# A change to a kernel

A Trainium2 kernel in Tile for eight cores. Each change is traced through the code before it is run; then its result is given, and at the end why.

## The reference

~~~python
import math
import jax, jax.numpy as jnp
from jax import lax
import numpy as np
D_MODEL = 2048
BATCH = 1
SEQ = 256
DEPTH = 1
CHUNK = 64
EPS = 1e-6
ATTN_WIDTH = D_MODEL // 2
HEAD_DIM = 64
N_Q_HEADS = ATTN_WIDTH // HEAD_DIM
N_KV_HEADS = max(1, N_Q_HEADS // 8)
Q_PER_KV = N_Q_HEADS // N_KV_HEADS
WINDOW = 128
WINDOW_CHUNKS = max(1, WINDOW // CHUNK)
KEY_BLOCK = WINDOW_CHUNKS * CHUNK
RET_WIDTH = D_MODEL - ATTN_WIDTH
RET_HEAD_DIM = 256
N_RET_HEADS = RET_WIDTH // RET_HEAD_DIM
D_FF = 4 * D_MODEL
KV_WIDTH = N_KV_HEADS * HEAD_DIM
IN_COLS = ATTN_WIDTH + 2 * KV_WIDTH + 4 * RET_WIDTH
N_MOD = 6
kernel_name = "hybrid_swa_sink_retention_block"
def _alibi_slopes(n_heads):
    return np.array([2.0 ** (-8.0 * (h + 1) / n_heads) for h in range(n_heads)], dtype=np.float32)
def _retention_log_gammas(n_heads):
    return np.log(1.0 - 2.0 ** (-5.0 - np.arange(n_heads, dtype=np.float64))).astype(np.float32)
def rmsnorm(x, g):
    xf = x.astype(jnp.float32)
    y = xf * lax.rsqrt(jnp.mean(xf * xf, axis=-1, keepdims=True) + EPS)
    return (y * g.astype(jnp.float32)).astype(x.dtype)
def modulate(h, shift, scale):
    return h * (1.0 + scale[:, None, :]) + shift[:, None, :]
def _band(t, n_chunks):
    parts = []
    for w in range(WINDOW_CHUNKS - 1, -1, -1):
        shifted = jnp.pad(t, ((0, 0), (w, 0), (0, 0), (0, 0), (0, 0)))[:, :n_chunks]
        parts.append(shifted)
    return jnp.concatenate(parts, axis=2)
def sliding_window_attention(q, k, v, sinks):
    b, t = q.shape[0], q.shape[1]
    n_chunks = t // CHUNK
    qc = q.reshape(b, n_chunks, CHUNK, N_KV_HEADS, Q_PER_KV, HEAD_DIM)
    kb = _band(k.reshape(b, n_chunks, CHUNK, N_KV_HEADS, HEAD_DIM), n_chunks)
    vb = _band(v.reshape(b, n_chunks, CHUNK, N_KV_HEADS, HEAD_DIM), n_chunks)
    scores = jnp.einsum('bcqhgd,bckhd->bchgqk', qc, kb).astype(jnp.float32) * (HEAD_DIM ** -0.5)
    q_pos = (WINDOW_CHUNKS - 1) * CHUNK + np.arange(CHUNK)
    k_pos = np.arange(KEY_BLOCK)
    dist = jnp.asarray(np.abs(q_pos[:, None] - k_pos[None, :]).astype(np.float32))
    slopes = jnp.asarray(_alibi_slopes(N_Q_HEADS)).reshape(N_KV_HEADS, Q_PER_KV)
    scores = scores - slopes[:, :, None, None] * dist
    key_chunk = jnp.arange(n_chunks)[:, None] - (WINDOW_CHUNKS - 1) + jnp.asarray(k_pos // CHUNK)[None, :]
    valid = (key_chunk >= 0)[None, :, None, None, None, :]
    scores = jnp.where(valid, scores, jnp.float32(-1e30))
    s = sinks.astype(jnp.float32).reshape(N_KV_HEADS, Q_PER_KV)[None, None, :, :, None, None]
    m = jnp.maximum(jnp.max(scores, axis=-1, keepdims=True), s)
    p = jnp.exp(scores - m)
    probs = p / (jnp.sum(p, axis=-1, keepdims=True) + jnp.exp(s - m))
    out = jnp.einsum('bchgqk,bckhd->bcqhgd', probs.astype(v.dtype), vb)
    return out.reshape(b, t, N_Q_HEADS * HEAD_DIM)
def retention(q, k, v):
    b, t = q.shape[0], q.shape[1]
    n_chunks = t // CHUNK
    f32 = jnp.float32
    def to_chunks(a):
        return a.astype(f32).reshape(b, n_chunks, CHUNK, N_RET_HEADS, RET_HEAD_DIM).transpose(1, 0, 3, 2, 4)
    qc, kc, vc = to_chunks(q), to_chunks(k) * (RET_HEAD_DIM ** -0.5), to_chunks(v)
    log_g = jnp.asarray(_retention_log_gammas(N_RET_HEADS))
    idx = jnp.arange(CHUNK, dtype=f32)
    intra_decay = jnp.exp(log_g[:, None, None] * jnp.abs(idx[:, None] - idx[None, :]))
    cross_decay = jnp.exp(log_g[:, None] * (idx + 1.0))
    state_decay = jnp.exp(log_g[:, None] * (CHUNK - 1.0 - idx))
    chunk_decay = jnp.exp(log_g * CHUNK)
    def step(state, xs):
        qi, ki, vi = xs
        a = jnp.einsum('bhqd,bhkd->bhqk', qi, ki) * intra_decay[None]
        o = jnp.einsum('bhqk,bhkv->bhqv', a, vi)
        o = o + jnp.einsum('bhqd,bhdv->bhqv', qi, state) * cross_decay[None, :, :, None]
        state = state * chunk_decay[None, :, None, None] + jnp.einsum(
            'bhkd,bhkv->bhdv', ki * state_decay[None, :, :, None], vi)
        return state, o
    s0 = jnp.zeros((b, N_RET_HEADS, RET_HEAD_DIM, RET_HEAD_DIM), f32)
    _, outs = lax.scan(step, s0, (qc, kc, vc))
    return outs.transpose(1, 0, 3, 2, 4).reshape(b, t, N_RET_HEADS, RET_HEAD_DIM)
def head_group_norm(y, g):
    mu = jnp.mean(y, axis=-1, keepdims=True)
    var = jnp.mean(jnp.square(y - mu), axis=-1, keepdims=True)
    yn = (y - mu) * lax.rsqrt(var + EPS)
    return yn.reshape(y.shape[0], y.shape[1], -1) * g.astype(jnp.float32)
def setup_float32(seed: int = 0) -> dict:
    key = jax.random.key(0)
    ks = jax.random.split(key, 16)
    f32 = jnp.float32
    nrm = lambda k, shape, s: jax.random.normal(k, shape, f32) * s
    return {
        "x": nrm(ks[0], (BATCH, SEQ, D_MODEL), 1.0),
        "c": nrm(ks[1], (BATCH, D_MODEL), 1.0),
        "w_ada": nrm(ks[2], (DEPTH, D_MODEL, N_MOD * D_MODEL), 0.5 * D_MODEL ** -0.5),
        "b_ada": nrm(ks[3], (DEPTH, N_MOD * D_MODEL), 0.01),
        "g_mix": 1.0 + nrm(ks[4], (DEPTH, D_MODEL), 0.02),
        "w_in": nrm(ks[5], (DEPTH, D_MODEL, IN_COLS), D_MODEL ** -0.5),
        "beta_attn": 1.0 + nrm(ks[6], (DEPTH, ATTN_WIDTH), 0.02),
        "sinks": nrm(ks[7], (DEPTH, N_Q_HEADS), 1.0),
        "g_ret": 1.0 + nrm(ks[8], (DEPTH, RET_WIDTH), 0.02),
        "w_out": nrm(ks[9], (DEPTH, D_MODEL, D_MODEL), D_MODEL ** -0.5),
        "g_ffn": 1.0 + nrm(ks[10], (DEPTH, D_MODEL), 0.02),
        "w1": nrm(ks[11], (DEPTH, D_MODEL, D_FF), D_MODEL ** -0.5),
        "w2": nrm(ks[12], (DEPTH, D_FF, D_MODEL), D_FF ** -0.5),
        "g_final": 1.0 + nrm(ks[13], (D_MODEL,), 0.02),
    }
def reference_float32(x, c, w_ada, b_ada, g_mix, w_in, beta_attn, sinks, g_ret, w_out, g_ffn, w1, w2, g_final):
    b, t, _ = x.shape
    for layer in range(DEPTH):
        mod = c @ w_ada[layer] + b_ada[layer]
        sh1, sc1, gt1, sh2, sc2, gt2 = jnp.split(mod, N_MOD, axis=-1)
        h = modulate(rmsnorm(x, g_mix[layer]), sh1, sc1)
        proj = h @ w_in[layer]
        cuts = np.cumsum([ATTN_WIDTH, KV_WIDTH, KV_WIDTH, RET_WIDTH, RET_WIDTH, RET_WIDTH])
        qa, ka, va, qr, kr, vr, gr = jnp.split(proj, cuts, axis=-1)
        ya = sliding_window_attention(
            qa.reshape(b, t, N_Q_HEADS, HEAD_DIM),
            ka.reshape(b, t, N_KV_HEADS, HEAD_DIM),
            va.reshape(b, t, N_KV_HEADS, HEAD_DIM),
            sinks[layer]) * beta_attn[layer]
        yr = retention(qr.reshape(b, t, N_RET_HEADS, RET_HEAD_DIM),
                       kr.reshape(b, t, N_RET_HEADS, RET_HEAD_DIM),
                       vr.reshape(b, t, N_RET_HEADS, RET_HEAD_DIM))
        yr = (jax.nn.silu(gr.astype(jnp.float32)) * head_group_norm(yr, g_ret[layer])).astype(x.dtype)
        y = jnp.concatenate([ya.astype(x.dtype), yr], axis=-1) @ w_out[layer]
        x = x + gt1[:, None, :] * y
        h2 = modulate(rmsnorm(x, g_ffn[layer]), sh2, sc2)
        f = jnp.square(jax.nn.relu(h2 @ w1[layer])) @ w2[layer]
        x = x + gt2[:, None, :] * f
    return rmsnorm(x, g_final)
_drawn_inputs = setup_float32
def setup_float32(seed=0):
    import zlib
    import numpy as np
    out = dict(_drawn_inputs(seed))
    spreads = {}
    factors = {'b_ada': 2.878,
     'g_mix': 5.408,
     'beta_attn': 25.723,
     'sinks': 8.0,
     'g_ret': 38.336,
     'g_ffn': 18.901,
     'g_final': 7.88}
    for name, (base, spread) in spreads.items():
        noise = np.random.default_rng([zlib.crc32(name.encode()), seed]).standard_normal(out[name].shape)
        drawn = base * np.exp(spread * noise) if base else spread * noise
        out[name] = __import__('jax').numpy.asarray(drawn.astype(out[name].dtype))
    for name, factor in factors.items():
        out[name] = (out[name] * factor).astype(out[name].dtype)
    return out
def setup_inputs():
    return {k: jnp.asarray(v).astype(jnp.bfloat16) for k, v in setup_float32(0).items()}
def reference(**inputs):
    out = reference_float32(**{k: v.astype(jnp.float32) for k, v in inputs.items()})
    return jax.tree.map(lambda v: v.astype(jnp.bfloat16), out)
~~~

## The kernel

This version passes the check below.

~~~python
import numpy as np
import ml_dtypes
import concourse.bass as bass
from concourse import mybir
from concourse.kernels.custom_comms.operand import DstId, remote_transfer
from concourse.libnrt import PhysicalAddress
from concourse.replica_groups import get_dma_mask_from_physical, logical_to_physical_core_id
BF = mybir.dt.bfloat16
F32 = mybir.dt.float32
ALU = mybir.AluOpType
ACTF = mybir.ActivationFunctionType
AX = mybir.AxisListType
CORES = ("core_a", "core_b", "hbm")
EPS = 1e-6
def input_shard_spec():
    return {
        "w_out": (None, None, CORES),
        "w1": (None, None, CORES),
        "w2": (None, CORES, None),
        "g_ffn": (None, CORES),
        "g_final": (CORES,),
    }
def _slopes():
    slopes = np.array([2.0 ** (-8.0 * (h + 1) / 16) for h in range(16)], dtype=np.float32)
    return -np.repeat(slopes.reshape(8, 2), 64, axis=1).reshape(8, 128, 1)
def _decay():
    log_g = np.log(1.0 - 2.0 ** (-5.0 - np.arange(4, dtype=np.float64))).astype(np.float32)
    k = np.arange(256)[:, None]
    q = np.arange(256)[None, :]
    out = np.zeros((8, 128, 2, 128), np.float32)
    for r in range(8):
        h, p = r // 2, r % 2
        m = np.exp(log_g[h].astype(np.float64) * np.abs(q - k)) * (k // 64 <= q // 64) / 16.0
        m = m[:, 128 * p:128 * p + 128]
        out[r] = m.reshape(2, 128, 128).transpose(1, 0, 2)
    return out.astype(ml_dtypes.bfloat16)
def kernel(tc, ins, outs):
    nc = tc.nc
    slope_d = nc.inline_tensor(_slopes(), "slope_tab")
    decay_d = nc.inline_tensor(_decay(), "decay_tab")
    ident_d = nc.inline_tensor(np.eye(128, dtype=ml_dtypes.bfloat16), "ident_tab")
    x, w_ada, w_in = ins["x"], ins["w_ada"], ins["w_in"]
    out = outs[0]
    with tc.sbuf_pool(name="sb", bufs=1) as sb, tc.psum_pool(name="ps", bufs=7) as ps, tc.manual_schedule():
        def T(shape, dt, name):
            return sb.tile(shape, dt, name=name)
        def bank(dt=F32):
            return ps.tile([128, 512 if dt == F32 else 1024], dt, name="bank", tag="bank")
        def peer(arm, rank):
            phys = logical_to_physical_core_id(arm.logical - arm.logical % 8 + rank, arm.node_id_4)
            return PhysicalAddress.from_phys(phys, node_id=arm.node_id_4), get_dma_mask_from_physical(int(arm) % 128, phys)
        def arms():
            for arm in tc.SwitchCoreId([mybir.EngineType.Pool], n=256):
                yield arm, arm.logical % 8
        scratch = ps.tile([128, 512], F32, name="scratch", tag="scratch", bufs=1)
        V, S, G, P = nc.vector, nc.scalar, nc.gpsimd, nc.tensor
        S.preload_act_table_set("natural_log_exp_and_others")
        epsc = T([128, 1], F32, "epsc")
        V.memset(epsc[:], EPS)
        def rsqrt(dst, src, scale):
            S.activation(dst, src, ACTF.Ln, bias=epsc[0:dst.shape[0], :], scale=scale)
            S.activation(dst, dst, ACTF.Exp, scale=-0.5)
        busy = T([128, 512], BF, "busy")
        V.memset(busy[:], 0.0)
        def warm(n, cols=512):
            for _ in range(n):
                P.matmul(scratch[:, 0:cols], busy[:, 0:128], busy[:, 0:cols], start=True, stop=True)
        modr = T([128, 8, 2, 2], F32, "modr")
        d1 = T([128, 12, 128], BF, "d1")
        d2 = T([128, 3, 256], F32, "d2")
        ya = T([128, 8, 256], BF, "ya")
        yr = T([128, 8, 2, 128], BF, "yr")
        uu = T([128, 8, 2, 258], BF, "uu")
        ssr = T([8, 2, 256], BF, "ssr")
        fr0 = [T([128, 8, 128], BF, f"fr0{h}") for h in range(2)]
        fr1a = T([128, 8, 128], BF, "fr1a")
        fr1c = T([128, 8, 64], BF, "fr1c")
        fr1b = T([128, 8, 64], BF, "fr1b")
        fin = [T([128, 8, 132], F32, f"fin{t}") for t in range(2)]
        xs = T([128, 2, 2048], BF, "xs")
        ad1 = sb.tile([128, 16, 2, 256], BF, name="ad1", tag="tA")
        wi = sb.tile([128, 3, 16, 256], BF, name="wi", tag="tB")
        wo = T([128, 16, 256], BF, "wo")
        ad2a = sb.tile([128, 2, 16, 256], BF, name="ad2a", tag="tC")
        ad2b = T([128, 2, 16, 256], BF, "ad2b")
        w1 = T([128, 16, 1024], BF, "w1s")
        with tc.collective(
            replica_groups=[list(range(8))],
            shared_outs=[t[:] for t in (modr, d1, d2, ya, yr, uu, ssr, fr0[0], fr0[1], fr1a, fr1c, fr1b, fin[0], fin[1])],
            sems=17,
        ) as cc:
            sems = list(cc.sems)
            queue = []
            def hold(name, *insts):
                for i_ in insts:
                    tc.add_manual_dep(named[name], i_.ins.name, mybir.DependencyInfo(mybir.DependencyClass.Sync, mybir.DependencyReason.DATA))
            named = {}
            def load(name, dst, src, depth=4):
                ins = nc.sync.dma_start(out=dst, in_=src).ins
                if len(queue) >= depth:
                    tc.add_manual_dep(ins, queue[-depth].name, mybir.DependencyInfo(mybir.DependencyClass.Sync, mybir.DependencyReason.DATA))
                if name not in ("gretb", "decay", "xo"):
                    queue.append(ins)
                named[name] = ins
            for t in range(2):
                load(f"x{t}", xs[:, t, :], x[0, 128 * t:128 * t + 128, :])
            allp = nc.partition_id()
            pid = apid = gpid = allp
            par, hd, ghd = pid % 2, pid // 2, pid // 2
            wa = w_ada[0].rearrange("(k p) (m c) -> p k m c", p=128, m=6)
            for v in (1, 0):
                for kk in range(4):
                    load(f"ad1{v}{kk}", ad1[:, 4 * kk:4 * kk + 4, v, :], wa[:, 4 * kk:4 * kk + 4, v, bass.ds(pid * 256, 256)])
            wv = w_in[0].rearrange("(k p) c -> p k c", p=128)
            offs = [1280 + par * 2048 + hd * 256, 2304 + par * 2048 + hd * 256, par * 1024 + hd * (1 - par) * 256]
            def load_wi(b):
                for kk in range(4):
                    load(f"wi{b}{kk}", wi[:, b, 4 * kk:4 * kk + 4, :], wv[:, 4 * kk:4 * kk + 4, bass.ds(offs[b], 256)])
            alibi = T([128, 448], F32, "alibi")
            decay = T([128, 2, 128], BF, "decay")
            pick = T([128, 128], F32, "pick")
            nsl = T([128, 1], F32, "nsl")
            xo = T([128, 2, 256], BF, "xo")
            gretb = T([128, 256], BF, "gretb")
            load_wi(2)
            load_wi(0)
            load_wi(1)
            wov = ins["w_out"][0].rearrange("(k p) c -> p k c", p=128)
            for kk in range(4):
                load(f"wo{kk}", wo[:, 4 * kk:4 * kk + 4, :], wov[:, 4 * kk:4 * kk + 4, :])
            load("gretb", gretb[:], ins["g_ret"][0:1, bass.ds(hd * 256, 256)].broadcast_to([128, 256]))
            load("decay", decay[:], decay_d[:, :, :, :].rearrange("r p a b -> r p (a b)")[bass.ds(pid, 1)].rearrange("r p (a b) -> (r p) a b", a=2))
            def load_ada(i):
                m = (2, 4, 3, 5)[i]
                for kk in range(4):
                    load(f"ad2{i}{kk}", (ad2a, ad2b)[i // 2][:, i % 2, 4 * kk:4 * kk + 4, :], wa[:, 4 * kk:4 * kk + 4, m, bass.ds(pid * 256, 256)])
            for i in range(3):
                load_ada(i)
            w1v = ins["w1"][0].rearrange("(r j p) c -> p j r c", j=2, p=128)
            w1j = w1[:].rearrange("p (r j) c -> p j r c", j=2)
            for i in range(4):
                for kk in range(4):
                    j, h = kk // 2, kk % 2
                    load(f"w1{i}{kk}", w1j[:, j, 4 * h:4 * h + 4, 256 * i:256 * i + 256], w1v[:, j, 4 * h:4 * h + 4, 256 * i:256 * i + 256])
            rows = T([48, 128], BF, "rows")
            rows2 = T([16, 128], BF, "rows2")
            ident32 = T([128, 128], F32, "ident32")
            ident = T([128, 128], BF, "ident")
            bt = ins["b_ada"][0].rearrange("(m r q) -> m r q", m=6, r=8)
            V.memset(rows[:], 0.0)
            V.memset(rows2[:], 0.0)
            S.dma_start(out=rows[0:16, :], in_=ins["c"][0].rearrange("(k p) -> k p", p=128))
            S.dma_start(out=ident[:], in_=ident_d[:, :])
            for m in range(2):
                S.dma_start(out=rows[32 + 2 * m:34 + 2 * m, :], in_=bt[m, bass.ds(apid, 1), :].rearrange("r (j q) -> (r j) q", j=2))
            S.dma_start(out=rows[16:32, :], in_=ins["g_mix"][0].rearrange("(k p) -> k p", p=128))
            gfinb = T([128, 256], BF, "gfinb")
            sink = T([128, 1], BF, "sink")
            bias5 = T([128, 256], BF, "bias5")
            G.memset(bias5[:], 0.0)
            G.dma_start(out=bias5[0:1, :], in_=ins["b_ada"][0:1, bass.ds(gpid * 256 + 5 * 2048, 256)])
            for i, m in enumerate((2, 4, 3)):
                G.dma_start(out=rows2[2 * i:2 * i + 2, :], in_=bt[m, bass.ds(gpid, 1), :].rearrange("r (j q) -> (r j) q", j=2))
            G.tensor_copy(xo[:, 0, :], xs[:, 0, bass.ds(gpid * 256, 256)])
            G.dma_start(out=rows2[8:10, :], in_=ins["g_ffn"][0].rearrange("(j q) -> j q", j=2))
            G.dma_start(out=rows2[10:11, :], in_=ins["beta_attn"][0:1, bass.ds(gpid * 128, 128)])
            for s in range(2):
                G.dma_start(out=sink[64 * s:64 * s + 64, :], in_=ins["sinks"][0:1, bass.ds(gpid * 2 + s, 1)].broadcast_to([64, 1]))
            G.tensor_copy(xo[:, 1, :], xs[:, 1, bass.ds(gpid * 256, 256)])
            G.dma_start(out=nsl[:], in_=slope_d[:, :, :][bass.ds(gpid, 1)].rearrange("r p a -> (r p) a"))
            for s in range(2):
                for c0, n, base, step in ((0, 1, 0, 64), (64, 2, 64, -64), (192, 2, 0, 64), (320, 2, 64, -64)):
                    G.iota(alibi[64 * s:64 * s + 64, c0:c0 + 64 * n], [[step, n], [-1, 64]], base=base, channel_multiplier=1, allow_small_or_imprecise_dtypes=True)
            ss = T([128, 4], F32, "ss")
            rs1 = T([128, 2], F32, "rs1")
            xn = xs
            ht = T([128, 16, 256], BF, "ht")
            jvs = [ht[:, 8 * t:8 * t + 8, :].rearrange("p a b -> p (a b)") for t in range(2)]
            xt = [bank(BF) for _ in range(4)]
            def squares(t):
                jv = jvs[t]
                S.activation(jv[:, 0:1280], xs[:, t, 0:1280], ACTF.Square, accum_out=ss[:, 2 * t:2 * t + 1])
                V.scalar_tensor_tensor(jv[:, 1280:2048], xs[:, t, 1280:2048], 1.0, xs[:, t, 1280:2048], ALU.mult, ALU.mult, accum_out=ss[:, 2 * t + 1:2 * t + 2])
            def invrms(t):
                V.tensor_tensor(ss[:, 2 * t:2 * t + 1], ss[:, 2 * t:2 * t + 1], ss[:, 2 * t + 1:2 * t + 2], ALU.add)
                rsqrt(rs1[:, t:t + 1], ss[:, 2 * t:2 * t + 1], 1.0 / 2048)
            def flip(t, k0=0, k1=16):
                for k in range(k0, k1):
                    P.transpose(xt[k // 4][:, (k % 4) * 256 + 128 * t:(k % 4) * 256 + 128 * t + 128], xn[:, t, 128 * k:128 * k + 128], ident[:])
            squares(0)
            invrms(0)
            squares(1)
            V.tensor_copy(ident32[:], ident[:])
            V.tensor_scalar(xn[:, 0, :], xs[:, 0, :], rs1[:, 0:1], None, ALU.mult)
            rt = bank(BF)
            P.transpose(rt[:, 0:48], rows[:], ident[0:48, 0:48])
            colc = T([128, 48], BF, "colc")
            V.tensor_copy(colc[:], rt[:, 0:48])
            colf = T([128, 16], F32, "colf")
            V.tensor_copy(colf[:], rt[:, 0:16])
            flip(0)
            invrms(1)
            V.tensor_scalar(xn[:, 1, :], xs[:, 1, :], rs1[:, 1:2], None, ALU.mult)
            onesb = T([128, 128], BF, "onesb")
            V.memset(onesb[:], 1.0)
            for u in range(2):
                S.copy(pick[:, 64 * u:64 * u + 64], ident32[:, bass.ds(apid // 4 * 64, 64)])
            def gemv(dst, w, k0, k1, first, last):
                for k in range(k0, k1):
                    for j in range(2):
                        last_ = P.matmul(dst[:, j:j + 1], w[:, k, 128 * j:128 * j + 128], colc[:, k:k + 1], start=(first and k == k0 and j == 0), stop=(last and k == k1 - 1), skip_group_check=True)
                return last_
            mp = bank()
            def mod1(v, kk):
                return gemv(mp[:, 2 * v:2 * v + 2], ad1[:, :, v, :], 4 * kk, 4 * kk + 4, v == 1 and kk == 0, kk == 3)
            mod1(1, 0)
            mod1(1, 1)
            flip(1)
            mod1(1, 2)
            mod1(1, 3)
            mod1(0, 0)
            mod1(0, 1)
            mod1(0, 2)
            hold("wi23", mod1(0, 3))
            warm(4)
            S.activation(alibi[:], alibi[:], ACTF.Abs, scale=nsl[:])
            modc = T([128, 4], F32, "modc")
            V.tensor_tensor(modc[:], mp[:, 0:4], colc[:, 32:36], ALU.add)
            inc = cc.remote_dma_broadcast_einops(modr[:].rearrange("p r v j -> p r (v j)"), modc[:], remote_sem=sems[0], repeat="R p f -> S p R f")
            cc.wait_inc(sems[0], inc, acquire=[modr[:]])
            gsc = T([128, 8, 2], F32, "gsc")
            V.scalar_tensor_tensor(gsc[:], modr[:, :, 1, :], 1.0, colc[:, 16:32].rearrange("p (r j) -> p r j", j=2), ALU.add, ALU.mult)
            korder = [4 * (2 * a + c) + b for a in range(2) for b in range(4) for c in range(2)]
            for k in korder:
                src = xt[k // 4][:, (k % 4) * 256:(k % 4) * 256 + 256]
                sc_, sh_ = gsc[:, k // 2, k % 2:k % 2 + 1], modr[:, k // 2, 0, k % 2:k % 2 + 1]
                if k // 4 % 2:
                    S.activation(ht[:, k, :], src, ACTF.Identity, bias=sh_, scale=sc_)
                else:
                    V.tensor_scalar(ht[:, k, :], src, sc_, sh_, ALU.mult, ALU.add)
            s1 = sb.tile([128, 8, 128], BF, name="s1", tag="tE")
            s2 = sb.tile([128, 2, 256], F32, name="s2", tag="tD")
            def pair_send(sem, make):
                for arm, me in arms():
                    out_ = []
                    for e in range(2):
                        pa, mask = peer(arm, me - me % 2 + e)
                        dst, src = make(me % 2, e)
                        out_.append(remote_transfer(dst_ids=[DstId(rid=pa.rid, pnc=pa.pnc)], dma_engine_mask=mask & (0xFF if e == 0 else 0xFF00), remote_sem=sem.sem, src=src, dst=dst))
                    cc.remote_dma_fused(out_)
            def project(pj, b, k0, k1):
                for k in korder[k0:k1]:
                    for m in range(2):
                        last_ = P.matmul(pj[m][:, 0:256], wi[:, b, k, 128 * m:128 * m + 128], ht[:, k, :], start=(k == 0), stop=(k == 15))
                return last_
            def evac(pj, b):
                for d, eng in ((0, V.tensor_copy), (1, S.copy)):
                    eng(s1[:, 4 * b:4 * b + 4, :].rearrange("p (t d) f -> p t d f", d=2)[:, :, d], pj[d][:, 0:256].rearrange("p (t f) -> p t f", t=2))
            pj = [bank(), bank()]
            project(pj, 2, 0, 16)
            V.tensor_copy(s2[:, 0, :], pj[0][:, 0:256])
            S.copy(s2[:, 1, :], pj[1][:, 0:256])
            pair_send(sems[2], lambda q, e: (d2[:, 1:3, :], s2[:]) if q else (d2[:, 0, :], s2[:, e, :]))
            pj = [bank(), bank()]
            project(pj, 0, 0, 16)
            evac(pj, 0)
            pair_send(sems[1], lambda q, e: (d1[:, 8:12, :], s1[:, 0:4, :]) if q else (d1[:, 0:2, :], s1[:, 2 * e:2 * e + 2, :]))
            cc.wait_inc(sems[2], 16, acquire=[d2[:]])
            kp = bank()
            P.matmul(kp[:, 0:256], pick[:], d2[:, 1, :], start=True, stop=True)
            k2 = T([128, 256], F32, "k2")
            V.tensor_copy(k2[:], kp[:, 0:256])
            pieces = [(0, 0, 0, 64), (1, 64, 0, 128), (2, 192, 128, 64), (2, 256, 64, 64), (3, 320, 128, 128)]
            sp = bank()
            pj1 = [bank(), bank()]
            project(pj1, 1, 0, 4)
            for c, col, key, n in pieces:
                for a in range(2):
                    P.matmul(sp[64 * a:64 * a + 64, col:col + n], d2[64 * a:64 * a + 64, 0, 64 * c:64 * c + 64], k2[64 * a:64 * a + 64, key:key + n], start=True, stop=True)
            sc = T([128, 448], F32, "sc")
            V.scalar_tensor_tensor(sc[:], sp[:, 0:448], 0.125, alibi[:], ALU.mult, ALU.subtract)
            sinkf = T([128, 1], F32, "sinkf")
            V.tensor_copy(sinkf[:], sink[:])
            mx = T([128, 4], F32, "mx")
            V.tensor_reduce(mx[:, 0:1], sc[:, 0:64], AX.X, ALU.max)
            V.tensor_reduce(mx[:, 1:4], sc[:, 64:448].rearrange("p (c k) -> p c k", c=3), AX.X, ALU.max)
            V.tensor_scalar(mx[:], mx[:], sinkf[:], -1.0, ALU.max, ALU.mult)
            pr = T([128, 448], BF, "pr")
            rsum = T([128, 4], F32, "rsum")
            es = T([128, 4], F32, "es")
            segs = [(0, 64), (64, 128), (192, 128), (320, 128)]
            S.activation(es[:], mx[:], ACTF.Exp, bias=sinkf[:])
            for c, (o, n) in enumerate(segs):
                S.activation(pr[:, o:o + n], sc[:, o:o + n], ACTF.Exp, bias=mx[:, c:c + 1], accum_out=rsum[:, c:c + 1])
            project(pj1, 1, 4, 12)
            cc.wait_inc(sems[1], 16, acquire=[d1[:, 0:2, :], d1[:, 8:12, :]])
            vt = bank(BF)
            for t in range(2):
                for d in range(2):
                    P.transpose(vt[:, 256 * t + 128 * d:256 * t + 128 * d + 128], d1[:, 8 + 2 * t + d, :], ident[:])
            vv = T([128, 2, 256], BF, "vv")
            V.tensor_copy(vv[:].rearrange("p a b -> p (a b)"), vt[:, 0:512])
            hold("ad213", project(pj1, 1, 12, 16))
            evac(pj1, 1)
            pair_send(sems[13], lambda q, e: (d1[:, 2:4, :], s1[:, 4 + 2 * e:6 + 2 * e, :]) if q else (d1[:, 4:8, :], s1[:, 4:8, :]))
            va = bank()
            for t in range(2):
                P.transpose(va[:, 128 * t:128 * t + 128], d2[:, 2, 128 * t:128 * t + 128], ident32[:])
            vas = T([128, 3, 64], BF, "vas")
            agrp = apid // 4 * 64
            for t in range(2):
                S.copy(vas[:, t, :], va[:, bass.ds(agrp + 128 * t, 64)])
            S.copy(vas[0:64, 2, :], va[0:64, bass.ds(agrp + 128, 64)])
            S.copy(vas[64:128, 2, :], va[64:128, bass.ds(agrp, 64)])
            rt2 = bank(BF)
            P.transpose(rt2[:, 0:16], rows2[:], ident[0:16, 0:16])
            col2 = T([128, 16], F32, "col2")
            V.tensor_copy(col2[:], rt2[:, 0:16])
            V.tensor_tensor(rsum[:], rsum[:], es[:], ALU.add)
            V.reciprocal(rsum[:], rsum[:])
            warm(2)
            pt = bank(BF)
            for c, (o, n) in enumerate(segs):
                V.tensor_scalar(pr[:, o:o + n], pr[:, o:o + n], rsum[:, c:c + 1], None, ALU.mult)
            for c, (o, n) in enumerate(segs):
                P.transpose(pt[0:n, 128 * c:128 * c + 128], pr[:, o:o + n], ident[:])
            pts = T([128, 4, 128], BF, "pts")
            V.tensor_copy(pts[0:64, 0, :], pt[0:64, 0:128])
            V.tensor_copy(pts[:, 1:4, :].rearrange("p a b -> p (a b)"), pt[:, 128:512])
            warm(1)
            yp = bank()
            for c in range(4):
                n = 64 if c == 0 else 128
                vi = (0, 0, 2, 1)[c]
                for a in range(2):
                    P.matmul(yp[64 * a:64 * a + 64, 64 * c:64 * c + 64], vas[0:n, vi, :], pts[0:n, c, 64 * a:64 * a + 64], start=True, stop=True)
            yas = T([128, 256], BF, "yas")
            V.tensor_scalar(yas[:], yp[:, 0:256], col2[:, 10:11], None, ALU.mult)
            inc_a = cc.remote_dma_broadcast_einops(ya[:], yas[:], remote_sem=sems[4], repeat="R p f -> S p R f")
            cc.wait_inc(sems[13], 16, acquire=[d1[:, 2:8, :]])
            st = bank()
            for kt in range(2):
                for d in range(2):
                    P.matmul(st[:, 128 * kt:128 * kt + 128], d1[:, 4 + 2 * kt + d, :], d1[:, d, :], start=(d == 0), stop=(d == 1))
            gt = bank(BF)
            for d in range(2):
                P.transpose(gt[:, 128 * d:128 * d + 128], d1[:, 2 + d, :], ident[:])
            sm = T([128, 2, 128], BF, "sm")
            V.tensor_tensor(sm[:], st[:, 0:256].rearrange("p (a b) -> p a b", a=2), decay[:], ALU.mult)
            warm(2)
            op = bank()
            for t in range(2):
                P.matmul(op[:, 0:256], sm[:, t, :], vv[:, t, :], start=(t == 0), stop=(t == 1))
            thg = sb.tile([128, 2, 256], F32, name="thg", tag="tF")
            th, gate = thg[:, 0, :], thg[:, 1, :]
            gx = gt[:, 0:256]
            S.activation(th[:], gx, ACTF.Abs)
            S.activation(th[:], th[:], ACTF.Exp, scale=-1.0)
            S.activation(th[:], th[:], ACTF.Ln, bias=1.0)
            V.tensor_tensor(gate[:], gx, gretb[:], ALU.mult)
            bn = T([128, 6], F32, "bn")
            mv = T([128, 2], F32, "mv")
            rr = T([128, 1], F32, "rr")
            V.bn_stats(bn[:], op[:, 0:256])
            V.bn_aggr(mv[:], bn[:])
            V.scalar_tensor_tensor(th[:], gx, 0.0, th[:], ALU.min, ALU.subtract)
            rsqrt(rr[:], mv[:, 1:2], 1.0)
            S.activation(th[:], th[:], ACTF.Exp)
            V.scalar_tensor_tensor(gate[:], op[:, 0:256], mv[:, 0:1], gate[:], ALU.subtract, ALU.mult)
            yro = T([128, 256], BF, "yro")
            V.scalar_tensor_tensor(yro[:], gate[:], rr[:], th[:], ALU.mult, ALU.mult)
            ap = bank()
            def mod2(i):
                gemv(ap[:, 2 * i:2 * i + 2], (ad2a, ad2b)[i // 2][:, i % 2], 0, 16, i == 0, True)
            mod2(0)
            warm(3)
            mod2(1)
            yt = bank(BF)
            for d in range(2):
                P.transpose(yt[:, 128 * d:128 * d + 128], yro[:, 128 * d:128 * d + 128], ident[:])
            yrs = T([128, 2, 128], BF, "yrs")
            hold("w101", S.copy(yrs[:].rearrange("p a b -> p (a b)"), yt[:, 0:256]))
            inc = cc.remote_dma_broadcast_einops(yr[:], yrs[:], remote_sem=sems[3], repeat="R p d f -> S p R d f")
            xtp = bank(BF)
            for j in range(2):
                for t in range(2):
                    P.transpose(xtp[:, 256 * j + 128 * t:256 * j + 128 * t + 128], xo[:, t, 128 * j:128 * j + 128], ident[:])
            S.preload_act_table_set("abs_reciprocal_sqrt_and_small")
            xto = T([128, 2, 256], BF, "xto")
            S.copy(xto[:].rearrange("p a b -> p (a b)"), xtp[:, 0:512])
            wp = [bank(), bank()]
            cc.wait_inc(sems[4], inc_a, acquire=[ya[:]])
            for j in range(2):
                for k in range(8):
                    P.matmul(wp[j][:, 0:256], wo[:, k, 128 * j:128 * j + 128], ya[:, k, :], start=(k == 0), stop=False, skip_group_check=True)
            mod = T([128, 6], F32, "mod")
            V.tensor_tensor(mod[:, 0:4], ap[:, 0:4], col2[:, 0:4], ALU.add)
            a2 = T([128, 2], F32, "a2")
            V.scalar_tensor_tensor(a2[:], mod[:, 2:4], 1.0, col2[:, 8:10], ALU.add, ALU.mult)
            ma = T([128, 2], F32, "ma")
            V.tensor_tensor(ma[:], mod[:, 0:2], a2[:], ALU.mult)
            xa = T([128, 2, 256], F32, "xa")
            for j in range(2):
                V.tensor_scalar(xa[:, j, :], xto[:, j, :], a2[:, j:j + 1], None, ALU.mult)
            mod2(2)
            sh2 = T([128, 2, 1], BF, "sh2")
            V.tensor_tensor(sh2[:].rearrange("p j o -> p (j o)"), ap[:, 4:6], col2[:, 4:6], ALU.add)
            inc_s = cc.remote_dma_broadcast_einops(uu[:, :, :, 256:257], sh2[:], remote_sem=sems[14], repeat="R p j f -> S p R j f")
            us = T([128, 2, 256], BF, "us")
            x2 = sb.tile([128, 2, 256], F32, name="x2", tag="tD")
            sq = T([128, 2, 256], BF, "sq")
            cc.wait_inc(sems[3], inc, acquire=[yr[:]])
            incs = []
            for j in range(2):
                for n in range(8):
                    h, d = n // 2, n % 2
                    P.matmul(wp[j][:, 0:256], wo[:, 8 + n, 128 * j:128 * j + 128], yr[:, 2 * h:2 * h + 2, d, :], start=False, stop=(n == 7), skip_group_check=True)
                u_ = V.scalar_tensor_tensor(us[:, j, 0:256], wp[j][:, 0:256], ma[:, j:j + 1], xa[:, j, :], ALU.mult, ALU.add)
                V.scalar_tensor_tensor(x2[:, j, :], wp[j][:, 0:256], mod[:, j:j + 1], xto[:, j, :], ALU.mult, ALU.add)
                S.activation(sq[:, j, :], x2[:, j, :], ACTF.Square)
                incs.append(cc.remote_dma_broadcast_einops(uu[:, :, j, 0:256], us[:, j, :], remote_sem=sems[5 + j], repeat="R p f -> S p R f"))
            hold("w110", u_)
            sp2 = bank()
            for j in range(2):
                P.matmul(sp2[0:1, 0:256], onesb[:, 0:1], sq[:, j, :], start=(j == 0), stop=(j == 1))
            ssl = T([1, 2, 256], BF, "ssl")
            V.tensor_copy(ssl[:, 0, :], sp2[0:1, 0:256])
            V.tensor_tensor(ssl[:, 1, :], sp2[0:1, 0:256], ssl[:, 0, :], ALU.subtract)
            inc = cc.remote_dma_broadcast_einops(ssr[:].rearrange("r a f -> r (a f)"), ssl[:].rearrange("r a f -> r (a f)"), remote_sem=sems[7], repeat="R p f -> S (R p) f")
            x2p = bank()
            for t in range(2):
                for j in range(2):
                    P.transpose(x2p[:, 256 * t + 128 * j:256 * t + 128 * j + 128], x2[:, j, 128 * t:128 * t + 128], ident32[:])
            x2t = sb.tile([128, 2, 256], F32, name="x2t", tag="tE")
            S.copy(x2t[:].rearrange("p a b -> p (a b)"), x2p[:])
            w2t = [sb.tile([128, 4, 2048], BF, name=f"w2{i}", tag=("tA", "tC")[i]) for i in range(2)]
            w2v = ins["w2"][0].rearrange("(k p) c -> p k c", p=128)
            for k in range(8):
                if k == 2:
                    load_ada(3)
                for kk in range(2):
                    load(f"w2{k}{kk}", w2t[k // 4][:, k % 4, 1024 * kk:1024 * kk + 1024], w2v[:, k, 1024 * kk:1024 * kk + 1024])
            nc.sync.dma_start(out=gfinb[:], in_=ins["g_final"][:].rearrange("(o f) -> o f", o=1).broadcast_to([128, 256]))
            late = sb.tile([128, 12288], BF, name="late", tag="tB")
            rb = T([128, 256], F32, "rb")
            ft = late[:, 8192:10240].rearrange("p (m f) -> p m f", m=8)
            cc.wait_inc(sems[14], inc_s, acquire=[uu[:, :, :, 256:257]])
            cc.wait_inc(sems[5], incs[0], acquire=[uu[:, :, 0, 0:256]])
            hps = {}
            fo = T([128, 2, 132], F32, "fo")
            G.memset(fo[:], 0.0)
            def up(m, j):
                if j == 0:
                    hps[m] = bank()
                n = 257
                for r in range(8):
                    P.matmul(hps[m][:, 0:n], w1[:, 2 * r + j, 128 * m:128 * m + 128], uu[:, r, j, 0:n], start=(j == 0 and r == 0), stop=(j == 1 and r == 7), skip_group_check=True)
            def act(m):
                hp = hps[m]
                z = sb.tile([128, 256], F32, name="z", bufs=2)
                rl = sb.tile([128, 256], BF, name="rl", bufs=2)
                bb = sb.tile([128, 1], F32, name="bb", bufs=2)
                S.copy(bb[:], hp[:, 256:257])
                V.tensor_tensor(z[:], hp[:, 0:256], rb[:], ALU.mult)
                S.activation(rl[:], z[:], ACTF.Relu, bias=bb[:])
                V.tensor_tensor(ft[:, m, :], rl[:], rl[:], ALU.mult)
            up(0, 0)
            up(1, 0)
            cc.wait_inc(sems[6], incs[1], acquire=[uu[:, :, 1, 0:256]])
            up(0, 1)
            up(1, 1)
            cc.wait_inc(sems[7], inc, acquire=[ssr[:]])
            rp = bank()
            for a in range(2):
                P.matmul(rp[:, 0:256], onesb[0:8, :], ssr[:, a, :], start=(a == 0), stop=(a == 1))
            S.activation(rb[:], rp[:, 0:256], ACTF.Abs_reciprocal_sqrt, bias=epsc[:], scale=1.0 / 2048)
            act(0)
            act(1)
            for m in range(2, 8):
                up(m, 0)
                up(m, 1)
                act(m)
            fs0 = [late[:, 1024 * h:1024 * h + 1024].rearrange("p (s f) -> p s f", s=8) for h in range(2)]
            fs1a = late[:, 2048:3072].rearrange("p (s f) -> p s f", s=8)
            fs1c = late[:, 3072:3584].rearrange("p (s f) -> p s f", s=8)
            fs1b = late[:, 3584:4096].rearrange("p (s f) -> p s f", s=8)
            w2c = [t[:].rearrange("p k (s g f) -> p k g s f", s=8, g=4) for t in w2t]
            dp = {}
            def down(t, g, k0=0, k1=8):
                if k0 == 0:
                    dp[t, g] = bank()
                for k in range(k0, k1):
                    P.matmul(dp[t, g][:], ft[:, k, 128 * t:128 * t + 128], w2c[k // 4][:, k % 4, g], start=(k == 0), stop=(k == 7))
            def take(t, g, eng, s0=0, s1_=8):
                dst = fs0[g // 2][:, :, 64 * (g % 2):64 * (g % 2) + 64] if t == 0 else fs1a[:, :, 64 * g:64 * g + 64] if g < 2 else (fs1c, fs1b)[g - 2]
                eng(dst[:, s0:s1_], dp[t, g][:].rearrange("p (s f) -> p s f", s=8)[:, s0:s1_])
            def swap(dst, src, sem):
                i_ = cc.remote_dma_broadcast_einops(dst[:], src, remote_sem=sem, rearrange="R p S f -> S p R f")
                cc.wait_inc(sem, i_, acquire=[dst[:]])
            gacc = sb.tile([128, 2, 256], F32, name="gacc", tag="tF")
            g2h = T([128, 2, 256], BF, "g2h")
            for k in range(16):
                V.scalar_tensor_tensor(gacc[:, k % 2, :], ad2b[:, 1, k, :], colf[:, k:k + 1], bias5[:] if k == 0 else busy[:, 0:256] if k == 1 else gacc[:, k % 2, :], ALU.mult, ALU.add)
            V.tensor_tensor(gacc[:, 0, :], gacc[:, 0, :], gacc[:, 1, :], ALU.add)
            V.tensor_copy(g2h[:, 0, :], gacc[:, 0, :])
            V.tensor_tensor(g2h[:, 1, :], gacc[:, 0, :], g2h[:, 0, :], ALU.subtract)
            for u in ((0, 0), (0, 1), (0, 2), (0, 3), (1, 0)):
                dp[u] = bank()
            for k in range(8):
                if k == 7:
                    down(1, 1, 0, 2)
                for g in range(4):
                    P.matmul(dp[0, g][:], ft[:, k, 0:128], w2c[k // 4][:, k % 4, g], start=(k == 0), stop=(k == 7))
                P.matmul(dp[1, 0][:], ft[:, k, 128:256], w2c[k // 4][:, k % 4, 0], start=(k == 0), stop=(k == 7))
            for g in range(4):
                take(0, g, V.tensor_copy if g % 2 else S.copy)
                if g % 2:
                    swap(fr0[g // 2], fs0[g // 2], sems[8 if g == 1 else 16])
            fob = fo[:].bitcast(BF)
            jk2 = T([128, 256], BF, "jk2")
            gt2b = T([128, 256], F32, "gt2b")
            fsum = late[:, 10240:12288].bitcast(F32).rearrange("p (r f) -> p r f", r=4)
            def close(src, t, c0, c1, acc):
                n = c1 - c0
                pg = sb.tile([128, 256], F32, name="pg", bufs=2)
                V.tensor_tensor(pg[:, 0:n], src, gt2b[:, c0:c1], ALU.mult)
                V.tensor_tensor(x2t[:, t, c0:c1], pg[:, 0:n], x2t[:, t, c0:c1], ALU.add)
                S.activation(jk2[:, 0:n], x2t[:, t, c0:c1], ACTF.Square, accum_out=acc)
                V.tensor_tensor(fob[:, t, c0:c1], x2t[:, t, c0:c1], gfinb[:, c0:c1], ALU.mult)
            def fold(fr_, t, c0, c1, acc):
                fp = bank()
                for r in range(8):
                    P.matmul(fp[:, 0:c1 - c0], ident[:], fr_[:, r, :], start=(r == 0), stop=(r == 7))
                close(fp[:, 0:c1 - c0], t, c0, c1, acc)
            def gather(t, w0, w1_, sem):
                return cc.remote_dma_broadcast_einops(fin[t][:, :, w0:w1_], fo[:, t, w0:w1_], remote_sem=sem, repeat="R p f -> S p R f")
            take(1, 0, S.copy)
            gbp = bank()
            for a in range(2):
                P.matmul(gbp[:, 0:256], onesb[:], g2h[:, a, :], start=(a == 0), stop=(a == 1))
            S.copy(gt2b[:], gbp[:, 0:256])
            down(1, 1, 2, 8)
            take(1, 1, S.copy)
            swap(fr1a, fs1a, sems[9])
            def presum(h):
                f_ = fsum[:, :, 128 * h:128 * h + 128]
                V.tensor_tensor(f_, fr0[h][:, 0:4, :], fr0[h][:, 4:8, :], ALU.add)
                V.tensor_tensor(f_[:, 0:2], f_[:, 0:2], f_[:, 2:4], ALU.add)
                V.tensor_tensor(f_[:, 0], f_[:, 0], f_[:, 1], ALU.add)
                return f_[:, 0]
            close(presum(0), 0, 0, 128, fo[:, 0, 128:129])
            inc_g = gather(0, 0, 64, sems[11])
            down(1, 2)
            take(1, 2, S.copy)
            swap(fr1c, fs1c, sems[15])
            second = presum(1)
            dph = [bank(), bank()]
            def last(u):
                for k in range(8):
                    P.matmul(dph[u][:, 0:256], ft[:, k, 128:256], w2c[k // 4][:, k % 4, 3, 4 * u:4 * u + 4], start=(k == 0), stop=(k == 7))
                S.copy(fs1b[:, 4 * u:4 * u + 4], dph[u][:, 0:256].rearrange("p (s f) -> p s f", s=4))
            last(0)
            close(second, 0, 128, 256, fo[:, 0, 129:130])
            inc_f = [inc_g + gather(0, 64, 132, sems[11])]
            last(1)
            swap(fr1b, fs1b, sems[10])
            tot = T([128, 2], F32, "tot")
            ob = late[:, 4096:8192].rearrange("p (t f) -> p t f", t=2)
            def total(t):
                cc.wait_inc(sems[11 + t], inc_f[t], acquire=[fin[t][:]])
                V.tensor_reduce(tot[:, t:t + 1], fin[t][:, :, 128:132], AX.XY, ALU.add)
                S.activation(tot[:, t:t + 1], tot[:, t:t + 1], ACTF.Abs_reciprocal_sqrt, bias=epsc[:], scale=1.0 / 2048)
            def scale(t):
                finb = fin[t][:].bitcast(BF)
                chunks = ((0, 1, V), (1, 3, V), (3, 5, S), (5, 8, V))
                for r0, r1, eng in chunks:
                    o_ = ob[:, t, 256 * r0:256 * r1].rearrange("p (r f) -> p r f", f=256)
                    i_ = finb[:, r0:r1, 0:256]
                    if eng is S:
                        S.activation(o_, i_, ACTF.Copy, scale=tot[:, t:t + 1])
                    else:
                        V.tensor_scalar(o_, i_, tot[:, t:t + 1], None, ALU.mult)
                for r0, r1, eng in chunks:
                    (S if eng is S and t else nc.sync).dma_start(out=out[0, 128 * t:128 * t + 128, 256 * r0:256 * r1], in_=ob[:, t, 256 * r0:256 * r1])
            total(0)
            fold(fr1a, 1, 0, 128, fo[:, 1, 128:129])
            inc_g = gather(1, 0, 64, sems[12])
            fold(fr1c, 1, 128, 192, fo[:, 1, 130:131])
            inc_g += gather(1, 64, 96, sems[12])
            fold(fr1b, 1, 192, 256, fo[:, 1, 129:130])
            inc_f.append(inc_g + gather(1, 96, 132, sems[12]))
            scale(0)
            total(1)
            scale(1)
~~~

## The check

Each version is built for the chip and then run in the instruction-level simulator with its race detector on. The run must end, and the outputs must be finite and agree with the reference within bounds. A version can fail by a data race, a semaphore race, a deadlock, NaN or inf, wrong values, a read of memory that it has not written, or a refusal by the build. The simulator fills memory that was never written with NaN and refuses most reads of bytes that still belong to an earlier tile. Tile gives a tile its slot at its first write; tiles of one tag take their slots in the order in which the code first writes them, while other ready work may be reordered; a deadlock over slots is found when the kernel is built.

## Change 1, to the kernel above

~~~diff
--- before.py
+++ after.py
@@ -130,9 +130,9 @@
                 load(f"wo{kk}", wo[:, 4 * kk:4 * kk + 4, :], wov[:, 4 * kk:4 * kk + 4, :])
             load("gretb", gretb[:], ins["g_ret"][0:1, bass.ds(hd * 256, 256)].broadcast_to([128, 256]))
             load("decay", decay[:], decay_d[:, :, :, :].rearrange("r p a b -> r p (a b)")[bass.ds(pid, 1)].rearrange("r p (a b) -> (r p) a b", a=2))
-            def load_ada(i):
+            def load_ada(i, a=0, b=4):
                 m = (2, 4, 3, 5)[i]
-                for kk in range(4):
+                for kk in range(a, b):
                     load(f"ad2{i}{kk}", (ad2a, ad2b)[i // 2][:, i % 2, 4 * kk:4 * kk + 4, :], wa[:, 4 * kk:4 * kk + 4, m, bass.ds(pid * 256, 256)])
             for i in range(3):
                 load_ada(i)
@@ -436,8 +436,8 @@
             w2t = [sb.tile([128, 4, 2048], BF, name=f"w2{i}", tag=("tA", "tC")[i]) for i in range(2)]
             w2v = ins["w2"][0].rearrange("(k p) c -> p k c", p=128)
             for k in range(8):
-                if k == 2:
-                    load_ada(3)
+                if k in (2, 7):
+                    load_ada(3, 0 if k == 2 else 3, 3 if k == 2 else 4)
                 for kk in range(2):
                     load(f"w2{k}{kk}", w2t[k // 4][:, k % 4, 1024 * kk:1024 * kk + 1024], w2v[:, k, 1024 * kk:1024 * kk + 1024])
             nc.sync.dma_start(out=gfinb[:], in_=ins["g_final"][:].rearrange("(o f) -> o f", o=1).broadcast_to([128, 256]))
@@ -520,18 +520,21 @@
             jk2 = T([128, 256], BF, "jk2")
             gt2b = T([128, 256], F32, "gt2b")
             fsum = late[:, 10240:12288].bitcast(F32).rearrange("p (r f) -> p r f", r=4)
-            def close(src, t, c0, c1, acc):
-                n = c1 - c0
-                pg = sb.tile([128, 256], F32, name="pg", bufs=2)
-                V.tensor_tensor(pg[:, 0:n], src, gt2b[:, c0:c1], ALU.mult)
-                V.tensor_tensor(x2t[:, t, c0:c1], pg[:, 0:n], x2t[:, t, c0:c1], ALU.add)
-                S.activation(jk2[:, 0:n], x2t[:, t, c0:c1], ACTF.Square, accum_out=acc)
-                V.tensor_tensor(fob[:, t, c0:c1], x2t[:, t, c0:c1], gfinb[:, c0:c1], ALU.mult)
-            def fold(fr_, t, c0, c1, acc):
+            def close(*parts):
+                pgs = [sb.tile([128, 128], F32, name="pg", bufs=3) for _ in parts]
+                for pg, (src, t, c0, c1, acc) in zip(pgs, parts):
+                    V.tensor_tensor(pg[:, 0:c1 - c0], src, gt2b[:, c0:c1], ALU.mult)
+                for pg, (src, t, c0, c1, acc) in zip(pgs, parts):
+                    V.tensor_tensor(x2t[:, t, c0:c1], pg[:, 0:c1 - c0], x2t[:, t, c0:c1], ALU.add)
+                    S.activation(jk2[:, 0:c1 - c0], x2t[:, t, c0:c1], ACTF.Square, scale=2048.0 ** -0.5, accum_out=acc)
+                for pg, (src, t, c0, c1, acc) in zip(pgs, parts):
+                    V.tensor_tensor(fob[:, t, c0:c1], x2t[:, t, c0:c1], gfinb[:, c0:c1], ALU.mult)
+            def fold(fr_):
                 fp = bank()
+                n = fr_.shape[2]
                 for r in range(8):
-                    P.matmul(fp[:, 0:c1 - c0], ident[:], fr_[:, r, :], start=(r == 0), stop=(r == 7))
-                close(fp[:, 0:c1 - c0], t, c0, c1, acc)
+                    P.matmul(fp[:, 0:n], ident[:], fr_[:, r, :], start=(r == 0), stop=(r == 7))
+                return fp[:, 0:n]
             def gather(t, w0, w1_, sem):
                 return cc.remote_dma_broadcast_einops(fin[t][:, :, w0:w1_], fo[:, t, w0:w1_], remote_sem=sem, repeat="R p f -> S p R f")
             take(1, 0, S.copy)
@@ -548,31 +551,34 @@
                 V.tensor_tensor(f_[:, 0:2], f_[:, 0:2], f_[:, 2:4], ALU.add)
                 V.tensor_tensor(f_[:, 0], f_[:, 0], f_[:, 1], ALU.add)
                 return f_[:, 0]
-            close(presum(0), 0, 0, 128, fo[:, 0, 128:129])
+            close((presum(0), 0, 0, 128, fo[:, 0, 128:129]))
             inc_g = gather(0, 0, 64, sems[11])
             down(1, 2)
             take(1, 2, S.copy)
             swap(fr1c, fs1c, sems[15])
             second = presum(1)
+            lastc = slice(192, 256)
+            gg = T([128, 3, 64], F32, "gg")
+            V.tensor_tensor(gg[:, 0], gt2b[:, lastc], gfinb[:, lastc], ALU.mult)
+            V.tensor_tensor(gg[:, 1], x2t[:, 1, lastc], gfinb[:, lastc], ALU.mult)
             dph = [bank(), bank()]
             def last(u):
                 for k in range(8):
                     P.matmul(dph[u][:, 0:256], ft[:, k, 128:256], w2c[k // 4][:, k % 4, 3, 4 * u:4 * u + 4], start=(k == 0), stop=(k == 7))
                 S.copy(fs1b[:, 4 * u:4 * u + 4], dph[u][:, 0:256].rearrange("p (s f) -> p s f", s=4))
             last(0)
-            close(second, 0, 128, 256, fo[:, 0, 129:130])
-            inc_f = [inc_g + gather(0, 64, 132, sems[11])]
             last(1)
             swap(fr1b, fs1b, sems[10])
+            close((second, 0, 128, 256, fo[:, 0, 129:130]))
+            inc_f = [inc_g + gather(0, 64, 132, sems[11])]
             tot = T([128, 2], F32, "tot")
             ob = late[:, 4096:8192].rearrange("p (t f) -> p t f", t=2)
             def total(t):
                 cc.wait_inc(sems[11 + t], inc_f[t], acquire=[fin[t][:]])
                 V.tensor_reduce(tot[:, t:t + 1], fin[t][:, :, 128:132], AX.XY, ALU.add)
                 S.activation(tot[:, t:t + 1], tot[:, t:t + 1], ACTF.Abs_reciprocal_sqrt, bias=epsc[:], scale=1.0 / 2048)
-            def scale(t):
+            def scale(t, chunks):
                 finb = fin[t][:].bitcast(BF)
-                chunks = ((0, 1, V), (1, 3, V), (3, 5, S), (5, 8, V))
                 for r0, r1, eng in chunks:
                     o_ = ob[:, t, 256 * r0:256 * r1].rearrange("p (r f) -> p r f", f=256)
                     i_ = finb[:, r0:r1, 0:256]
@@ -582,13 +588,18 @@
                         V.tensor_scalar(o_, i_, tot[:, t:t + 1], None, ALU.mult)
                 for r0, r1, eng in chunks:
                     (S if eng is S and t else nc.sync).dma_start(out=out[0, 128 * t:128 * t + 128, 256 * r0:256 * r1], in_=ob[:, t, 256 * r0:256 * r1])
+            close((fold(fr1a), 1, 0, 128, fo[:, 1, 128:129]), (fold(fr1c), 1, 128, 192, fo[:, 1, 130:131]))
+            inc_g = gather(1, 0, 64, sems[12])
+            inc_g += gather(1, 64, 96, sems[12])
+            fp = fold(fr1b)
+            pg = sb.tile([128, 128], F32, name="pg", bufs=3)
+            V.tensor_tensor(pg[:, 0:64], fp, gt2b[:, lastc], ALU.mult)
+            V.tensor_tensor(gg[:, 2], fp, gg[:, 0], ALU.mult)
+            V.tensor_tensor(pg[:, 64:128], pg[:, 0:64], x2t[:, 1, lastc], ALU.add)
+            V.tensor_tensor(fob[:, 1, lastc], gg[:, 2], gg[:, 1], ALU.add)
+            V.scalar_tensor_tensor(gg[:, 2], pg[:, 64:128], 1.0 / 2048, pg[:, 64:128], ALU.mult, ALU.mult, accum_out=fo[:, 1, 129:130])
+            inc_f.append(inc_g + gather(1, 96, 132, sems[12]))
             total(0)
-            fold(fr1a, 1, 0, 128, fo[:, 1, 128:129])
-            inc_g = gather(1, 0, 64, sems[12])
-            fold(fr1c, 1, 128, 192, fo[:, 1, 130:131])
-            inc_g += gather(1, 64, 96, sems[12])
-            fold(fr1b, 1, 192, 256, fo[:, 1, 129:130])
-            inc_f.append(inc_g + gather(1, 96, 132, sems[12]))
-            scale(0)
+            scale(0, ((0, 1, V), (1, 4, V), (4, 8, S)))
             total(1)
-            scale(1)
+            scale(1, ((0, 1, V), (1, 3, V), (3, 5, S), (5, 8, V)))
~~~

### Trace

1. The hunks, in the diff's order.
 - `load_ada(i, a=0, b=4)` loads a range of quarters.
 - In the w2 loop, quarters 0 to 2 of ada 3 are issued at k=2 and quarter 3 at k=7; this touches `ad2b[:, 1]` and the sync queue.
 - `close` takes several parts, pool tag "pg" becomes 3 slots of [128,128] F32, and Square gains `scale=2048.0 ** -0.5`.
 - `fold` returns a PSUM slice instead of calling `close`.
 - A new tile `gg` [128,3,64] F32 is filled from `gt2b`, `x2t` and `gfinb`.
 - `close(second...)` and its gather move behind `last(1)` and `swap(fr1b...)`.
 - `scale` takes its chunks as an argument.
 - The tail for t=1 moves before `total(0)`, and the last 64 columns are done inline with `1.0 / 2048`.
 - The body of `total` is printed as context and is unaltered.

2. Loads. At k=2, `range(0, 3)` gives `ad230`, `ad231`, `ad232`, and at k=7, `range(3, 4)` gives `ad233`, ahead of `w270`. Is every quarter that the `gacc` loop reads still loaded? That loop reads `ad2b[:, 1, k, :]` for k=0..15; quarter 3 covers rows 12 to 15. All four quarters are issued earlier in code than the reads, and Tile orders the reads behind the tracked writes. Each load after the first four has a dependency on the load four back in `queue`, which is always issued earlier, so these dependencies form no cycle among themselves. Closed.

3. Tag pg. First `close`: one part, slot 0. `close(second)`: slot 1. The two-part `close`: slot 2, then slot 0 again. The inline tile: slot 1. Could the two-part call block, since both tiles are written before either is read? The second tile needs slot 0, whose only readers belong to the first `close`, earlier in code and independent of this one. The widths 128, 128, 128, 64 and 64+64 fit in 128 columns. No cycle.

4. Space. The pg slots go from 2×1024 to 3×512 bytes, which is 512 fewer; `gg` adds 768. Net growth is 256 bytes per partition. Adding the tiles in bytes: the early tiles through `w1s` come to 164292; the small tables with `ht` and columns bring it to about 179700; `s1` and `s2` to 183800; the attention and retention tiles to about 194000; `xto`, `us`, `sq`, `xa`, `ssl`, `rb`, `fo` to about 202300; `z`, `rl`, `g2h`, `jk2`, `gt2b` to about 207900; pg and `gg` to about 210200. The Trainium skill's SBUF page puts the usable size near 208 KiB, 212992 bytes. About 2.7 KiB remain before padding; some two dozen tiny tiles padded to 32 bytes take under 1 KiB. It fits.

5. PSUM. `fold(fr1a)` and `fold(fr1c)` each take a bank and both are live while the two-part `close` runs, then `fold(fr1b)` takes another; the tag has seven. The banks of `dp` and `dph` were released by `take` and `last` before. Each fold accumulates over r=0..7 with start at r=0 and stop at r=7 in its own bank. The readers are V instructions, with one PSUM input each: `src` or `fp` against `gt2b`, and `fp` against `gg[:, 0]`. The PSUM page allows one tensor input from PSUM per VectorE instruction, so these are legal.

6. `gg`. Slot 0 holds gt·g, slot 1 holds x2·g, for columns 192 to 255 of t=1. Is `x2t[:, 1, lastc]` altered between that read and its later use? The only x2t writes for t=1 cover 0:128 and 128:192, so the value stays. `fob = fp·gt·g + x2·g` equals (fp·gt + x2)·g, the former result. `gg[:, 2]` is overwritten as the junk output only after `fob` has read it, both tracked accesses on V. The three slots are written before they are read.

7. Semaphores. Does sending the t=0 second gather after `swap(fr1b)` create a cycle between cores? The swap on each core sends `fs1b` and then waits for sem 10; what it sends depends on `last(0)` and `last(1)`, neither of which needs sem 11. Every core therefore reaches the gather. `inc_f[0]` is the sum of the two gathers on sem 11 and `inc_f[1]` the sum of three on sem 12; the two lists are appended before `total(0)` and `total(1)` read them. The sent spans 0:64, 64:96 and 96:132 cover each output and accumulator column: 64 words hold bf16 columns 0 to 127, 64:96 hold 128 to 191, and 96:132 hold 192 to 255 with the four sums. The sum columns are written by then: 128 and 130 by the two-part `close`, 129 inline, 131 by `G.memset(fo[:], 0.0)`.

8. Chunks. `((0, 1, V), (1, 4, V), (4, 8, S))` covers r=0..7 once; the stores for t=0 go through sync and read the matching parts of `ob`. Covered.

9. The arithmetic of the sum. ScalarE computes `func(scale * in + bias)` according to the Trainium skill's ScalarE page, so Square with scale 2048^-0.5 accumulates x²/2048. The inline line computes `(pg * 1/2048) * pg`, also x²/2048. All five sums (t=0 columns 128 and 129, t=1 columns 128, 130 and 129) are thus already divided by 2048, and `tensor_reduce` over eight cores gives mean(x²). Is the later division dropped to match? The line is `S.activation(tot..., ACTF.Abs_reciprocal_sqrt, bias=epsc[:], scale=1.0 / 2048)`, unaltered. It forms 1/sqrt(mean/2048 + 1e-6) where 1/sqrt(mean + 1e-6) is due.

10. Size of the error. With mean near 1, mean/2048 is about 4.9e-4, against eps 1e-6, so the factor is about 45 instead of 1. For larger means it approaches sqrt(2048) = 45.25. No other line divides by 45: `scale` multiplies `finb` by `tot` alone, and `fob` carries only x·g. Every output element is too large by about 45. The numbers stay finite: mean is positive and bf16 has range to spare.

11. Weighing. The reordered waits, the pg slots, the banks, and the `gg` reads are all closed by the lines cited. The double division by 2048 holds on every schedule and every row of both halves. The forecast is a run that ends with finite outputs that disagree with the reference by a factor near 45.

Verdict before the run: it gives wrong values (chance of passing: 3 in 100).

### Result

The version gave wrong values.

~~~text
AssertionError: relative error 4.425471e+01 > 2e-2
assert 44.2547086151651 < 0.02
~~~

## Trying a fix

Step 9 found the fault: the sums arrive already divided by 2048, and `total` divides again through `scale=1.0 / 2048`. The message's relative error 44.25 is a factor of about 45.25, the square root of 2048, minus one, against the bound 2e-2. The repair drops the second division.

~~~diff
--- before.py
+++ after.py
@@ -577,5 +577,5 @@
                 cc.wait_inc(sems[11 + t], inc_f[t], acquire=[fin[t][:]])
                 V.tensor_reduce(tot[:, t:t + 1], fin[t][:, :, 128:132], AX.XY, ALU.add)
-                S.activation(tot[:, t:t + 1], tot[:, t:t + 1], ACTF.Abs_reciprocal_sqrt, bias=epsc[:], scale=1.0 / 2048)
+                S.activation(tot[:, t:t + 1], tot[:, t:t + 1], ACTF.Abs_reciprocal_sqrt, bias=epsc[:])
             def scale(t, chunks):
                 finb = fin[t][:].bitcast(BF)
~~~

With the scale left at its default of 1, `total` forms 1/sqrt(mean + 1e-6) for both halves, since all five sums carry the division. The run already ended with finite values and no race report, and the patch moves no instruction, tile or semaphore. The remaining risk is a smaller numeric slip in the inline last 64 columns that the factor of 45 hid; their algebra matches the former lines, so it weighs little. Chance of passing: 95 in 100.

The patched version passed the check.

The run confirms that the patch cures the fault in the simulator; the patched version was not run on a chip. One edit in `total` serves both halves and adds no order. It gives up no part of the change: the producers keep their division. Mending the two producers instead, the `Square` scale in `close` and `1.0 / 2048` in the tail, would also leave one division.

## Why change 1 failed

The rule is that a mean takes one division by its length between the squares and the reciprocal root. It comes from the reference's `jnp.mean(xf * xf, axis=-1, keepdims=True) + EPS`, with the Trainium skill's ScalarE page placing `scale` before the function. Before the change, `close` used a plain `Square` and `total` alone divided. A chip would give the same wrong values (not run), because this is plain arithmetic and no checker rule is involved.

The trace in hindsight. The forecast was right. Step 9 decided it by setting the new scales against the unaltered `total`, and step 10's factor agrees with the measured error.

Step 7 is false in "then waits for sem 10": `cc.wait_inc` by default executes nothing, and later accesses of `fr1b` wait. Its "the two lists" is one list, `inc_f`.

Step 4's "About 2.7 KiB remain" recounts to 210374 bytes used before padding and about 2,450 left; it still fits.

The patched version leaves the slots, `gg`, the reordered gathers and the chunks as the change made them, so its pass settles those doubts for the simulator only. No second fault showed.

To carry over. When a change moves a normalising constant such as 1/2048 into the producers of a sum, check that the line consuming the sum, here the `scale` in `total`, drops it in the same change.
